# A change to a kernel

A Trainium2 kernel in raw Bass. Each change is traced through the code before it is run; then its result is given, and at the end why.

## The inputs

From the reference program:

~~~python
D_MODEL = 1024
BATCH = 1
SEQ = 256
DEPTH = 2
M_HEADS = 4
M_HEAD_DIM = 128
M_WIDTH = M_HEADS * M_HEAD_DIM
M_CONV = 4
M_CHUNK = 128
M_INIT = -1e30
ROPE_DIM = 64
ROPE_THETA = 10000.0
S_HEADS = 8
S_HEAD_DIM = ROPE_DIM
S_WIDTH = S_HEADS * S_HEAD_DIM
S_KV_RANK = 256
IDX_HEADS = 4
IDX_DIM = ROPE_DIM
IDX_TOPK_MAX = 256
S_QBLOCK = 64
DA_HEADS = 4
DA_HEAD_DIM = ROPE_DIM
DA_V_DIM = 2 * DA_HEAD_DIM
DA_WIDTH = DA_HEADS * DA_V_DIM
DA_QBLOCK = 128
N_BRANCH = 3
BRANCH_WIDTH = 512
FF_DIM = ((8 * D_MODEL + 3 * 256 - 1) // (3 * 256)) * 256
EPS = 1e-6
_SEG_SIZES = (
    2 * M_WIDTH,
    M_WIDTH,
    M_WIDTH,
    2 * M_HEADS,
    S_WIDTH,
    S_KV_RANK,
    IDX_HEADS * IDX_DIM,
    IDX_DIM,
    IDX_HEADS,
    2 * DA_HEADS * DA_HEAD_DIM,
    2 * DA_HEADS * DA_HEAD_DIM,
    DA_WIDTH,
    N_BRANCH * D_MODEL,
)
IN_COLS = sum(_SEG_SIZES)
RET_HEADS = 4
RET_QK_DIM = D_MODEL // RET_HEADS
RET_V_DIM = 2 * RET_QK_DIM
RET_V_TOTAL = RET_HEADS * RET_V_DIM
def setup_inputs(seed=0):
    out = dict(first_inputs(seed))
    for name, value in second_inputs(seed + 1).items():
        if name != "x":
            out[name + "_2"] = value
    return out
def setup_inputs(seed=0):
    import zlib
    import numpy as np
    out = dict(_drawn_inputs(seed))
    spreads = {}
    factors = {'b_gate': 2.691,
     'dsa_kv_norm_g': 3.349,
     'dsa_q_norm_g': 3.19,
     'dsa_k_norm_g': 8.0,
     'norm_ffn0_2': 3.4,
     'norm_final_2': 22.844,
     'norm_mix0_2': 4.488,
     'norm_mix1_2': 8.0,
     'norm_ffn1_2': 64.0}
    for name, (base, spread) in spreads.items():
        noise = np.random.default_rng([zlib.crc32(name.encode()), seed]).standard_normal(out[name].shape)
        drawn = base * np.exp(spread * noise) if base else spread * noise
        out[name] = __import__('jax').numpy.asarray(drawn.astype(out[name].dtype))
    for name, factor in factors.items():
        out[name] = (out[name] * factor).astype(out[name].dtype)
    return out
~~~

## The kernel

This version passes the check below. Parts that the changes do not touch are left out, as marked.

~~~python
import math
from contextlib import ExitStack
import numpy as np
import concourse.bass as bass
from concourse import mybir
F32 = mybir.dt.float32
F32R = mybir.dt.float32r
I32 = mybir.dt.int32
ALU = mybir.AluOpType
ACT = mybir.ActivationFunctionType
AX = mybir.AxisListType
P = 128
D = 1024
KT = D // P
SEQ = 256
TT = SEQ // P
DEPTH = 2
HALF = 512
# ... lines 19 to 28 left out
C_SQ, C_CKV, C_IQ, C_IK, C_IW, C_DQ, C_DK, C_DV, C_G = 2056, 2568, 2824, 3080, 3144, 3148, 3660, 4172, 4684
IN_COLS = 7756
FF1 = 2816
RH = 4
D_FF = 3584
NE = 8
UNIT = 2048
RING = 6
SPLITS = 4
HALVES = 4
LAYER_HALVES = DEPTH * KT
EARLY = 4
PARAMS = 6
GROUPS = D_FF // HALF
# ... lines 43 to 55 left out
G_MIX, G_FFN, G_CB, G_CW, G_MN, G_KV, G_DO = 0, 16, 32, 48, 112, 120, 124
G_ROWS_A = 126
G_MIX0, G_FFN0, G_MIX1, G_FFN1, G_CW2 = 126, 134, 142, 150, 158
# ... lines 59 to 61 left out
        self.name, self.sem = name, sem
        self.marked, self.seen = 0, {}
    def tick(self, n=1):
        self.marked += n
        return n
class Engine:
    def __init__(self, eng, name, points):
        self.eng, self.name = eng, name
        self.points, self.at_point = points, {}
    def next(self, sig, n=1):
        sig.seen[self.name] = sig.seen.get(self.name, 0) + n
        return sig.seen[self.name]
    def latest(self, sig):
        return sig.marked
    def point(self, name, sig):
        i = self.at_point[name, sig.name] = self.at_point.get((name, sig.name), -1) + 1
        return self.points[name][i][sig.name]
def build(nc, a, out):
    ctx = ExitStack()
    with ctx:
        def sb(name, shape, dt=F32):
            return ctx.enter_context(nc.sbuf_tensor(name, shape, dt))
# ... lines 84 to 98 left out
            ybuf_tmp_high = room.enter_context(nc.sbuf_tensor("ybuf_tmp_high", [P, 3 * 4 * SEQ + 4 * HALF], F32R))
        ybuf = sb("ybuf", [P, 3 * 4 * SEQ])
# ... lines 101 to 103 left out
        tmp = sb("tmp", [P, 4, HALF])
# ... lines 105 to 107 left out
        xsum = sb("xsum", [P, 4, TT])
        xhalf = sb("xhalf", [P, 2, TT])
# ... lines 110 to 127 left out
            oT_high = room.enter_context(nc.sbuf_tensor("oT_high", [P, 2 * KT, SEQ], F32R))
        xs = sb("xs", [P, TT, D])
        xnT = sb("xnT", [P, KT, SEQ])
        kv = xs
        with ExitStack() as mixers:
            def mx(name, shape):
                return mixers.enter_context(nc.sbuf_tensor(name, shape, F32))
# ... lines 135 to 141 left out
            pbuf = mx("pbuf", [P, 6, HALF])
# ... lines 143 to 145 left out
            pT = mx("pT", [P, 2, HALF])
            yb = mx("yb", [P, TT, HALF])
        with ExitStack() as ffns:
            def fx(name, shape, dt=F32R):
                return ffns.enter_context(nc.sbuf_tensor(name, shape, dt))
# ... lines 151 to 158 stand in the diff
        def overlay(name, skip, shape, dt=F32):
            with ExitStack() as room:
                if skip:
                    room.enter_context(nc.sbuf_tensor(name + "_skip", [P, skip // 4], F32))
# ... lines 163 to 168 stand in the diff
        oT_low = overlay("oT_low", 56 * K, [P, 2 * KT, SEQ], F32R)
        rv = overlay("ret_v", 72 * K, [P, TT, 4 * HALF])
        yparts = overlay("yparts", 56 * K, [P, 2, KT, SEQ], F32R)
        cC = overlay("conv_c", 72 * K, [P, KT, SEQ])
        cu = overlay("conv_u", 80 * K, [P, KT, SEQ])
        bank = [ctx.enter_context(nc.psum_tensor(f"bank{i}", [P, HALF], F32)) for i in range(8)]
        zt = z[:, :].rearrange("p (t c) -> p t c", t=TT)
        def zc(tt, col, n):
            return zt[:, tt, col - C_O:col - C_O + n]
# ... lines 178 to 183 left out
        putT = ckvT
        ysb = xnT[:, :, :].rearrange("p (s k) t -> p s (k t)", s=2)
# ... lines 186 to 197 left out
        for_act = signal("bank_for_act")
        for_dve = signal("bank_for_dve")
        act_freed = signal("act_emptied")
        dve_freed = signal("dve_emptied")
# ... lines 202 to 206 left out
        x_low = signal("inputs_low")
# ... lines 208 to 215 left out
        xs_act = signal("xs_by_act")
        xs_dve = signal("xs_by_dve")
# ... lines 218 to 228 left out
        diff_dve = signal("differential_weights")
        yb_dve = signal("branch_token_major")
        mrg_dve = signal("merged")
# ... lines 232 to 241 left out
        late = signal("second_tables_loaded")
# ... lines 243 to 245 left out
        unit_of_half, half_read, half_free = [], [], []
# ... lines 247 to 273 left out
        groups1 = [(512 * i, 512) for i in range(5)] + [(2560, 256)]
        groups2 = [(512 * i, 512) for i in range(7)]
        def units_of(groups):
            return sum(2 * group_units(i, groups)[0] + group_units(i, groups)[1] for i in range(len(groups) + 1))
        layer_splits = units_of(groups1)
        dense_splits = DEPTH * layer_splits + units_of(groups2)
# ... lines 280 to 286 stand in the diff
            li = min(m // layer_splits, DEPTH)
# ... lines 288 to 292 left out
        def _(eng):
# ... lines 294 to 303 left out
            def take(shape):
                n = issued[0]
                issued[0] += 1
                eng.wait_ge(loaded[n % RING].sem, 16 * (n // RING + 1))
                return place(n, shape)
# ... lines 309 to 330 left out
            def half_done(ins=None, sig=None):
                if ins is not None:
                    ins.then_inc(used.sem, used.tick())
                half_read.append((sig or used, (sig or used).marked))
            def free_bank(b):
                for sig, token in last.pop(b, []):
                    eng.wait_ge(sig.sem, token)
            def fill(pool):
                i = turn.get(pool, 0)
                turn[pool] = i + 1
                b = pool[i % len(pool)]
                free_bank(b)
                return b
            def hand(ins, b, who):
                sig, banks = (for_act, act_banks) if who == "act" else (for_dve, dve_banks)
                ins.then_inc(sig.sem, sig.tick())
                banks.append(b)
# ... lines 348 to 353 stand in the diff
                points.setdefault(name, []).append(
                    {act_freed.name: for_act.marked, dve_freed.name: for_dve.marked})
# ... lines 356 to 363 left out
            def mm3(o, l, r, first, final):
                mm(o, l(0), r(0), first, False)
                mm(o, l(0), r(1), False, False)
                return mm(o, l(1), r(0), False, final)
            def transposes(src_of, n_src, who, pool=ALL, rows=P):
                b = fill(pool)
                for i in range(n_src):
                    ins = nc.tensor.transpose(bank[b][:, i * P:i * P + rows], src_of(i), ident[0:rows, 0:rows])
                hand(ins, b, who)
                last_bank[0] = b
            def filler(products):
                if products:
                    b = fill(LOW)
                    for _ in range(products):
                        mm(bank[b][:, :], ident, const[:, 0:HALF], True, True)
            def norm_transposes(late=False, idle=(0, 0)):
# ... lines 380 to 383 left out
                src = x if late else xs
                for kp in range(4):
                    if late and kp % 2 == 0:
                        eng.wait_ge(dve_freed.sem, half_added[kp // 2])
                    transposes(lambda i: src[:, i % 2, (2 * kp + i // 2) * P:(2 * kp + i // 2 + 1) * P], 4,
                               "act" if kp % 2 == 0 else "dve")
                filler(idle[1])
# ... lines 391 to 410 stand in the diff
                if k == KT - 1:
# ... lines 412 to 424 left out
            def chunk_split(who):
# ... lines 426 to 433 left out
                hand(ins[1], b[0], who)
# ... lines 435 to 457 stand in the diff
                eng.wait_ge(act_freed.sem, pe.point("xnT", act_freed))
                eng.wait_ge(dve_freed.sem, pe.point("xnT", dve_freed))
# ... lines 460 to 488 left out
            def tiles(body, big):
                if big is None:
                    body(1)
                else:
# ... lines 493 to 499 stand in the diff
                    w = take_split(shape)
                    def body(tt):
                        c = slice(tt * P, (tt + 1) * P)
                        ins = []
                        for k in range(first, first + shape[0]):
                            input_ready(k)
# ... lines 506 to 512 stand in the diff
                hand(ins[0], b[1], who)
# ... lines 514 to 516 left out
            def turn_hidden(n, big=None):
                eng.wait_ge(dve_freed.sem, pe.point("up", dve_freed))
                b = [fill(LOW), fill(LOW)]
                def body(tt):
                    return [nc.tensor.transpose(bank[b[tt]][:, f * P:(f + 1) * P],
                                                hb[:, tt, f * P:(f + 1) * P], ident) for f in range(n // P)]
# ... lines 523 to 529 left out
            def down_split(n, first, ends, big=None, units=(0, 1)):
                eng.wait_ge(hidden_low.sem, hidden_at[0])
                for u in units[:n // 256]:
                    w = take_split((2, 1024))
                    def body(tt):
                        c = slice(tt * P, (tt + 1) * P)
                        return [mm3(bank[4 + 2 * tt + h][:, :], lambda i: hidden(i, ends)[:, f, c],
                                    lambda i: w[i][:, f % 2, h * HALF:(h + 1) * HALF],
                                    first and f == 0, ends and f == n // P - 1)
                                for f in (2 * u, 2 * u + 1) for h in range(2)]
                    ins = tiles(body, big)
                    if not ends or u < n // 256 - 1:
                        ins[-1].then_inc(used.sem, used.tick())
# ... lines 543 to 550 stand in the diff
            def before_last(n, n_last, big=None):
                down_split(n, False, False, big, units=(0,))
                turn_hidden(n_last, big)
# ... lines 554 to 567 stand in the diff
                down_split(groups[-1][1], False, True)
# ... lines 569 to 575 left out
            def layer(li):
# ... lines 577 to 585 left out
                def gate_tiles(branch):
                    for i in range(2):
                        yield from chunk_tiles(512, bias=6 * li + 2 * branch + i)
                    point("gates")
                def gates(branch):
                    for _ in gate_tiles(branch):
                        pass
# ... lines 593 to 647 left out
                def turn_branch():
                    for half in range(2):
# ... lines 650 to 660 stand in the diff
# ... lines 661 to 685 left out
                    eng.wait_ge(act_freed.sem, pe.point("pT", act_freed))
# ... lines 687 to 695 left out
                eng.wait_ge(dve_freed.sem, pe.point("dsa", dve_freed))
# ... lines 697 to 700 left out
                gates(0)
# ... lines 702 to 740 stand in the diff
                b = fill(ALL)
# ... lines 742 to 760 left out
            def mlstm_values():
                eng.wait_ge(act_freed.sem, pe.point("v", act_freed))
                for h in range(4):
                    eng.wait_ge(dve_freed.sem, pe.point("weights", dve_freed))
# ... lines 765 to 768 left out
                    hand(ins, b, "dve")
# ... lines 770 to 776 stand in the diff
# ... lines 777 to 791 left out
            for h in range(RH):
                eng.wait_ge(dve_freed.sem, pe.point("ret_w", dve_freed))
# ... lines 794 to 797 left out
                mm(bank[b][:, :], rw[:, h, P:SEQ], rv[:, 0, h * HALF:(h + 1) * HALF], True, False)
# ... lines 799 to 808 stand in the diff
                chunk_split("act")
                point("ret_g")
                turn_o(h - 1)
# ... lines 812 to 826 stand in the diff
                    point("conv2 " + part)
# ... lines 828 to 834 stand in the diff
            b = fill(ALL)
# ... lines 836 to 872 left out
            def turn_put():
                b = fill((4, 5, 6, 7))
                for s in range(2):
# ... lines 876 to 887 stand in the diff
                    return mm(bank[b][:, :], putT[:, s, tt * P:(tt + 1) * P], ysb[:, s, h * HALF:(h + 1) * HALF], **kw)
                with eng.If(big):
                    for out in outs:
                        product(1, out, first=True, final=False)
                        product(0, out, first=False, final=True).then_inc(for_dve.sem, 1)
# ... lines 893 to 929 left out
        def _(eng):
# ... lines 931 to 933 left out
            def A(out, in_, func, **kw):
                return nc.scalar.activation(out, in_, func, **kw)
            def take():
                eng.wait_ge(for_act.sem, act.next(for_act))
                nth[0] += 1
                return bank[act_banks[nth[0] - 1]]
            def copy(dst, n=HALF, view=None, scale=1.0):
                b = take()
                ins = A(dst, b[:, 0:n] if view is None else view(b), ACT.Copy, scale=scale)
                return ins.then_inc(act_freed.sem, act_freed.tick())
            def roots(o, i):
                eng.wait_ge(mean_sq.sem, act.next(mean_sq))
                A(o, i, ACT.Sqrt).then_inc(root.sem, root.tick())
            def evac_features(gain, dst, pairs):
                for kp in pairs:
                    b = take()
                    for j in range(2):
                        k = 2 * kp + j
                        g = 1.0 if gain is None else gcol[:, gain + k:gain + k + 1]
                        ins = A(dst[:, k, :], b[:, j * SEQ:(j + 1) * SEQ], ACT.Copy, scale=g)
# ... lines 954 to 970 stand in the diff
                        ins = A(dst[:, 0, k, :], b[:, j * SEQ:(j + 1) * SEQ], ACT.Copy,
                                scale=gcol[:, gain + k:gain + k + 1])
                    ins.then_inc(act_freed.sem, act_freed.tick())
            nth_half = [0]
            def half_highs(count):
# ... lines 976 to 1011 left out
            def hidden_high(n, late):
# ... lines 1013 to 1020 stand in the diff
                        hidden_high(groups[i - 1][1], i == len(groups))
                    if i < len(groups):
                        gated(groups[i][1], normed=False)
# ... lines 1024 to 1043 stand in the diff
                for c in range(4):
                    copy(cpad[:, 2 * c:2 * c + 2, 3:SEQ + 3], view=lambda b: b[:, :].rearrange("p (f t) -> p f t", f=2))
                def z_evac(col, n, func=ACT.Copy):
                    for tt in range(TT):
                        b = take()
                        A(zc(tt, col, n), b[:, 0:n], func).then_inc(act_freed.sem, act_freed.tick())
                def gates(branch):
                    for i in range(2):
                        z_evac(C_G + (2 * branch + i) * HALF, HALF, ACT.Sigmoid)
# ... lines 1053 to 1110 left out
                for h in range(M_HEADS):
                    eng.wait_ge(dve_freed.sem, act.point("exponents", dve_freed))
# ... lines 1113 to 1117 left out
                roots(hsum[:, 2, kY:kY + 8], hsum[:, 1, kY:kY + 8])
# ... lines 1119 to 1127 stand in the diff
                    ins = A(yT[:, 2, 2 * half:2 * half + 2, :].rearrange("p f t -> p (f t)"), b[:, :], ACT.Copy,
# ... lines 1129 to 1143 stand in the diff
                for r in (0, 32):
# ... lines 1145 to 1147 left out
                A(lam[:, 1, :], lam[:, 0, :], ACT.Exp).then_inc(lam_act.sem, lam_act.tick())
# ... lines 1149 to 1181 left out
                o_highs()
# ... lines 1183 to 1190 stand in the diff
            for c in range(4):
# ... lines 1192 to 1216 left out
        def _(eng):
# ... lines 1218 to 1220 left out
            def take():
                eng.wait_ge(for_dve.sem, dve.next(for_dve))
                nth[0] += 1
                return bank[dve_banks[nth[0] - 1]]
# ... lines 1225 to 1244 left out
            def evac_features(gain):
                for kp in (1, 3):
# ... lines 1247 to 1254 left out
                    ins.then_inc(dve_freed.sem, dve_freed.tick())
            BY_TILE = ((0, 0), (0, 1), (1, 0), (1, 1))
            BY_HALF = ((0, 0), (1, 0), (0, 1), (1, 1))
            def norm(gain, evacuate=None):
                norm_inverse()
# ... lines 1260 to 1267 stand in the diff
                    for j in range(2):
# ... lines 1269 to 1272 left out
                    ins.then_inc(x_low.sem, 1)
            def weights_low(units):
                for _ in range(units):
                    n, m = unit_of_split[nth_split[0]], nth_split[0]
                    nth_split[0] += 1
                    sig, value = high_of(m)
                    eng.wait_ge(sig.sem, value)
                    V.tensor_tensor(split[:, split_place(m), 1, :], ring[:, n % RING, :],
                                    split[:, split_place(m), 0, :].bitcast(F32),
                                    ALU.subtract).then_inc(low_made.sem, low_made.tick())
            nth_half = [0]
            def half_lows(count):
                for _ in range(count):
# ... lines 1286 to 1288 left out
                    high, low = place_half(h, by_column)
# ... lines 1290 to 1296 left out
            def turned_low(kp):
# ... lines 1298 to 1304 stand in the diff
                    b = take()
                    o = x[:, tt, h * HALF:(h + 1) * HALF]
# ... lines 1307 to 1312 stand in the diff
                    b = take()
# ... lines 1314 to 1338 left out
                        hidden_product(groups[i][1], normed=False)
# ... lines 1340 to 1370 stand in the diff
                then(V.tensor_tensor(sq, src, src, ALU.mult))
# ... lines 1372 to 1537 left out
            def layer(li):
# ... lines 1539 to 1608 left out
                for tt in range(TT):
                    b = take()
                    ins = V.tensor_tensor(heads(yb[:, tt, :], 8), heads(b[:, :], 8), bc(psum_row[:, 1, 8 * tt:8 * tt + 8], HD),
                                          ALU.mult)
# ... lines 1613 to 1620 stand in the diff
                            if first:
                                emptied(V.tensor_tensor(m, b[:, :], g, ALU.mult))
                            else:
                                t = tmp[:, 2 * (tt % 2) + h, :]
                                emptied(V.tensor_tensor(t, b[:, :], g, ALU.mult))
# ... lines 1626 to 1632 stand in the diff
# ... lines 1633 to 1636 left out
                for n in range(8):
# ... lines 1638 to 1646 left out
                    if n in (3, 5, 7):
                        ins.then_inc(diff_dve.sem, diff_dve.tick())
                for tt in range(TT):
                    b = take()
                    V.tensor_copy(yb[:, tt, :], b[:, :]).then_inc(dve_freed.sem, dve_freed.tick())
                eng.wait_ge(dve_freed.sem, dve.latest(dve_freed))
# ... lines 1653 to 1669 stand in the diff
# ... lines 1670 to 1713 left out
                    eng.wait_ge(act_freed.sem, dve.point("input", act_freed))
# ... lines 1715 to 1725 left out
            half_lows(4)
# ... lines 1727 to 1734 stand in the diff
            add_to_x(BY_TILE[2:] + BY_TILE[:2])
# ... lines 1736 to 1805 left out
            def picks(e):
                for tt in range(TT):
                    s, g = (route[:, i, tt, e:e + 1] for i in range(2))
                    V.tensor_scalar(pick[:, tt, :], iota, s, None, ALU.is_equal)
                    ins = V.tensor_scalar(pickg[:, tt, :], iota, s, g, ALU.is_equal, ALU.mult)
                ins.then_inc(pick_dve.sem, pick_dve.tick())
# ... lines 1812 to 1892 left out
                def gates(branch):
                    for i in range(2):
                        columns(w_in, C_G + (2 * branch + i) * HALF)
# ... lines 1896 to 1940 left out
    for tt in range(TT):
# ... lines 1942 to 1986 left out
~~~

## The check

Each version is built for the chip and then run in the instruction-level simulator with its race detector on. The run must end, and the outputs must be finite and agree with the reference within bounds. A version can fail by a data race, a semaphore race, a deadlock, NaN or inf, wrong values, a read of memory that it has not written, or a refusal by the build. The simulator fills memory that was never written with NaN and refuses most reads of bytes that still belong to an earlier tile.

## Change 1, to the kernel above

~~~diff
--- before.py
+++ after.py
@@ -151,8 +151,8 @@
             parts = fx("parts", [P, 2, KT + 4, SEQ])
             split = fx("split", [P, SPLITS, 2, UNIT])
         late_halves = [oT_high[:, KT:2 * KT, :].rearrange("p k t -> p (k t)"), ybuf_tmp_high[:, 0:UNIT],
-                       oT_high[:, 0:KT, :].rearrange("p k t -> p (k t)"),
-                       ybuf_tmp_high[:, 3 * 4 * SEQ:3 * 4 * SEQ + UNIT]]
+                       ybuf_tmp_high[:, 3 * 4 * SEQ:3 * 4 * SEQ + UNIT],
+                       oT_high[:, 0:KT, :].rearrange("p k t -> p (k t)")]
         late_hidden = [oT_high[:, KT + 4 * i:KT + 4 * i + 4, :] for i in range(2)]
         def hidden(i, late):
             return late_hidden[i] if late else parts[:, i, KT:KT + 4, :]
@@ -163,6 +163,7 @@
                 return room.enter_context(nc.sbuf_tensor(name, shape, dt))
         K = 1024
         xparts = overlay("xparts", 0, [P, 2, KT, SEQ], F32R)
+        merged_parts = [overlay("merged_high", 4 * K, [P, KT, SEQ], F32R), overlay("merged_low", 16 * K, [P, KT, SEQ], F32R)]
         halves = overlay("halves", 24 * K, [P, HALVES, 2, UNIT // 2], F32R)
         rw = overlay("ret_weights", 16 * K, [P, RH, 384])
         rg = overlay("ret_gate", 56 * K, [P, RH, TT, HALF])
@@ -280,7 +281,7 @@
         def split_place(m):
             if m < DEPTH * layer_splits:
                 return m % SPLITS
-            return (m - (DEPTH * layer_splits if m < dense_splits else dense_splits) + SPLITS - 1) % SPLITS
+            return (3, 2, 0, 1)[(m - (DEPTH * layer_splits if m < dense_splits else dense_splits)) % SPLITS]
         def high_of(m):
             if m >= dense_splits:
                 return high_act, EARLY * DEPTH + m - dense_splits + 1
@@ -348,6 +349,7 @@
                 last[b] = [(act_freed if who == "act" else dve_freed, sig.marked)]
             ALL = tuple(range(8))
             LOW = (0, 1, 2, 3)
+            HIGH = (4, 5, 6, 7)
             def mm(o, l, r, first, final, **kw):
                 return nc.tensor.matmul(o, l, r, start=first, stop=final, **kw)
             def point(name):
@@ -391,20 +393,23 @@
             def give_low(b):
                 last[b].append((x_low, x_low.marked + x_low.tick()))
                 low_banks.append(b)
-            def input_split(late=False, idle=(0, 0)):
-                filler(idle[0])
-                if not late:
-                    eng.wait_ge(xs_act.sem, pe.next(xs_act))
-                    eng.wait_ge(xs_dve.sem, pe.next(xs_dve))
-                src = x if late else xs
-                for kp in range(4):
-                    if late and kp % 2 == 0:
-                        eng.wait_ge(dve_freed.sem, half_added[kp // 2])
-                    transposes(lambda i: src[:, i % 2, (2 * kp + i // 2) * P:(2 * kp + i // 2 + 1) * P], 4, "act")
+            def turn_input(src, pairs, pool=ALL):
+                for kp in pairs:
+                    transposes(lambda i: src[:, i % 2, (2 * kp + i // 2) * P:(2 * kp + i // 2 + 1) * P], 4, "act", pool)
                     point("input")
                     give_low(last_bank[0])
-                filler(idle[1])
+            def input_split():
+                filler(5)
+                eng.wait_ge(xs_act.sem, pe.next(xs_act))
+                eng.wait_ge(xs_dve.sem, pe.next(xs_dve))
+                turn_input(xs, range(4))
+                filler(1)
                 inputs_at[0] = x_low.marked - 3
+            def turn_residual(h):
+                eng.wait_ge(dve_freed.sem, half_added[h])
+                turn_input(x, (2 * h, 2 * h + 1), HIGH)
+                if h == 0:
+                    inputs_at[0] = x_low.marked - 1
             def input_ready(k):
                 if inputs_at[0] and k % 2 == 0:
                     eng.wait_ge(x_low.sem, inputs_at[0] + k // 2)
@@ -435,23 +440,31 @@
                 hand(ins[3], b[1], who)
                 half_done(sig=for_act)
             def to_x_split(lhs, ntile, ready, name="out"):
-                bs = [fill(ALL) for _ in range(4)]
-                for k in range(ntile):
+                bs = [fill(LOW) for _ in range(4)]
+                def product(k, w, h, tt):
+                    return mm3(bank[bs[2 * h + tt]][:, :], lambda i: lhs(i, k, tt),
+                               lambda i: w[i][:, h * HALF:(h + 1) * HALF], k == 0, k == ntile - 1)
+                for k in range(ntile - 2):
                     ready(k)
                     w = take_half(k % 2, False)
-                    for h in range(2):
+                    half_done([product(k, w, h, tt) for h in range(2) for tt in range(TT)][-1])
+                w = {}
+                for k in (ntile - 2, ntile - 1):
+                    ready(k)
+                    w[k] = take_half(k % 2, False)
+                for h in range(2):
+                    for k in (ntile - 2, ntile - 1):
+                        if name != "routed" and (h, k) == (1, ntile - 1):
+                            turn_residual(0)
                         for tt in range(TT):
-                            ins = mm3(bank[bs[2 * tt + h]][:, :], lambda i: lhs(i, k, tt),
-                                      lambda i: w[i][:, h * HALF:(h + 1) * HALF], k == 0, k == ntile - 1)
+                            ins = product(k, w[k], h, tt)
                             if k == ntile - 1:
-                                hand(ins, bs[2 * tt + h], "dve")
+                                hand(ins, bs[2 * h + tt], "dve")
                                 point("x")
-                        if k == ntile - 1:
-                            half_added[h] = for_dve.marked
-                    if k < ntile - 1:
-                        half_done(ins)
-                    else:
-                        half_done(sig=for_dve)
+                        if (h, k) == (1, ntile - 2):
+                            half_done(ins)
+                    half_added[h] = for_dve.marked
+                half_done(sig=for_dve)
                 point(name)
             def xnT_wait():
                 point("xnT")
@@ -493,7 +506,7 @@
                     with eng.If(big):
                         body(1)
                 return body(0)
-            def gate_or_up(n, who, big=None):
+            def gate_or_up(n, who, big=None, between=None):
                 b = [fill(LOW), fill(LOW)]
                 shape = (4, 512) if n == 512 else (8, 256)
                 for first in range(0, KT, shape[0]):
@@ -506,7 +519,12 @@
                             ins.append(mm3(bank[b[tt]][:, 0:n], lambda i: parts[:, i, k, c],
                                            lambda i: w[i][:, k - first, :], k == 0, k == KT - 1))
                         return ins
-                    ins = tiles(body, big)
+                    if between is not None and first == 0:
+                        body(1)
+                        between()
+                        ins = body(0)
+                    else:
+                        ins = tiles(body, big)
                     if first + shape[0] < KT:
                         ins[-1].then_inc(used.sem, used.tick())
                         split_done(used, 1)
@@ -543,8 +561,8 @@
                         split_done(used, 1)
                 if ends:
                     who = "dve" if big is None else "act"
-                    for i, b, w in ((0, 6, "dve"), (1, 7, "dve"), (2, 4, who), (3, 5, who)):
-                        hand(ins[i], b, w)
+                    for i, b in ((0, 6), (1, 7), (2, 4), (3, 5)):
+                        hand(ins[i], b, who)
                         if big is None:
                             point("x")
                     split_done(for_dve if big is None else for_act, 1)
@@ -554,14 +572,15 @@
                 down_split(n, False, False, big, units=(1,))
                 hidden_at[0] = hidden_low.marked
             def ffn(groups):
-                for b in (4, 5, 6, 7):
-                    free_bank(b)
                 for i, (_, n) in enumerate(groups):
                     if i:
                         turn_hidden(groups[i - 1][1])
                         hidden_at[0] = hidden_low.marked
-                    gate_or_up(n, "act")
+                    gate_or_up(n, "act", between=None if i else lambda: turn_residual(1))
                     gate_or_up(n, "dve")
+                    if i == 1:
+                        for b in HIGH:
+                            free_bank(b)
                     if 0 < i < len(groups) - 1:
                         down_split(groups[i - 1][1], i == 1, False)
                 before_last(groups[-2][1], groups[-1][1])
@@ -650,11 +669,16 @@
                         transposes(lambda i: yb[:, i % 2, (2 * half + i // 2) * P:(2 * half + i // 2 + 1) * P], 4,
                                    "act")
                     point("branch")
+                def turn_merged(h):
+                    eng.wait_ge(mrg_dve.sem, pe.next(mrg_dve))
+                    turn_input(xs, (2 * h, 2 * h + 1), HIGH if h else ALL)
                 def branch(br):
                     eng.wait_ge(act_freed.sem, pe.point("branch", act_freed))
                     views = [take((2, 1024)), take((2, 1024))]
-                    for tt in range(TT):
-                        for h in range(2):
+                    for h in range(2):
+                        for tt in range(TT):
+                            if br == 2 and (h, tt) == (1, 1):
+                                turn_merged(0)
                             b = fill(ALL)
                             for k in range(4):
                                 ins = mm(bank[b][:, :], yT[:, br, k, tt * P:(tt + 1) * P],
@@ -702,39 +726,46 @@
                 eng.wait_ge(yb_dve.sem, pe.next(yb_dve))
                 turn_branch()
                 head_scores(2)
-                gates(2)
+                between = gate_tiles(2)
+                for _ in range(3):
+                    next(between)
+                steps = [(0, 0), (1, 0), (1, 1)]
+                def turn_diff(tt, jj):
+                    eng.wait_ge(diff_dve.sem, pe.next(diff_dve))
+                    transposes(lambda i: pbuf[:, 2 * (tt + jj), i * P:(i + 1) * P], 4, "act")
+                    point("pT")
+                turn_diff(*steps[0])
+                next(between)
+                next(between, None)
                 half_free.append((for_act, for_act.marked))
                 eng.wait_ge(act_freed.sem, pe.point("dv", act_freed))
-                for tt in range(TT):
-                    bo = fill(ALL)
-                    for jj in range(tt + 1):
-                        eng.wait_ge(diff_dve.sem, pe.next(diff_dve))
-                        transposes(lambda i: pbuf[:, 2 * (tt + jj), i * P:(i + 1) * P], 4, "act")
-                        point("pT")
-                        eng.wait_ge(act_freed.sem, pe.point("pT", act_freed))
-                        for i in range(4):
-                            h = i if tt == 0 else 2 * jj + i // 2
-                            s = 0 if tt == 0 else i % 2
-                            ins = mm(bank[bo][:, h * P:(h + 1) * P], pT[:, (tt + jj) % 2, i * P:(i + 1) * P],
-                                     zc(s, C_DV + h * P, P), s == 0, s == tt)
-                    hand(ins, bo, "dve")
+                for n, (tt, jj) in enumerate(steps):
+                    if n < 2:
+                        turn_diff(*steps[n + 1])
+                    if jj == 0:
+                        bo = fill(ALL)
+                    eng.wait_ge(act_freed.sem, pe.point("pT", act_freed))
+                    for i in range(4):
+                        h = i if tt == 0 else 2 * jj + i // 2
+                        s = 0 if tt == 0 else i % 2
+                        ins = mm(bank[bo][:, h * P:(h + 1) * P], pT[:, (tt + jj) % 2, i * P:(i + 1) * P],
+                                 zc(s, C_DV + h * P, P), s == 0, s == tt)
+                    if jj == tt:
+                        hand(ins, bo, "dve")
                 branch(0)
                 half_free.append((for_dve, for_dve.marked))
                 eng.wait_ge(yb_dve.sem, pe.next(yb_dve))
                 turn_branch()
                 branch(2)
-                eng.wait_ge(mrg_dve.sem, pe.next(mrg_dve))
-                for kp in range(4):
-                    transposes(lambda i: xs[:, i % 2, (2 * kp + i // 2) * P:(2 * kp + i // 2 + 1) * P], 4, "act")
-                    point("input")
-                    give_low(last_bank[0])
-                half_free.extend([(for_act, for_act.marked), (mrg_dve, li + 1)])
-                merged_at = x_low.marked - 3
+                half_free.append((mrg_dve, 2 * li + 2))
+                merged_at = x_low.marked - 1
                 def merged_ready(k):
+                    if k == 1:
+                        turn_merged(1)
+                        half_free.append((for_act, for_act.marked))
                     if k % 2 == 0:
                         eng.wait_ge(x_low.sem, merged_at + k // 2)
-                to_x_split(lambda i, k, tt: xparts[:, i, k, tt * P:(tt + 1) * P], KT, merged_ready)
-                input_split(late=True)
+                to_x_split(lambda i, k, tt: merged_parts[i][:, k, tt * P:(tt + 1) * P], KT, merged_ready)
                 ffn(groups1)
             def mlstm_weights():
                 eng.wait_ge(row_dve.sem, pe.next(row_dve))
@@ -770,7 +801,7 @@
             for li in range(DEPTH):
                 layer(li)
             new_stage()
-            input_split(idle=(5, 1))
+            input_split()
             for _ in range(8):
                 feature_split("dve")
             chunk_split("act")
@@ -799,10 +830,10 @@
                 ins = mm(bank[b][:, :], rw[:, h, SEQ:384], rv[:, 1, h * HALF:(h + 1) * HALF], False, True)
                 hand(ins, b, "act")
             point("ret_o")
-            def turn_o(h):
+            def turn_o(h, pool=ALL):
                 eng.wait_ge(rets_dve.sem, pe.next(rets_dve))
                 for fp in (2 * h, 2 * h + 1):
-                    transposes(lambda i: rv[:, i % 2, (2 * fp + i // 2) * P:(2 * fp + i // 2 + 1) * P], 4, "act")
+                    transposes(lambda i: rv[:, i % 2, (2 * fp + i // 2) * P:(2 * fp + i // 2 + 1) * P], 4, "act", pool)
                     point("input")
                     give_low(last_bank[0])
             for h in range(1, RH):
@@ -812,15 +843,14 @@
             o_at = x_low.marked - 2 * (RH - 1) + 1
             def o_ready(k):
                 if k == 4:
-                    turn_o(RH - 1)
+                    turn_o(RH - 1, HIGH)
                     point("o turned")
                 if k % 2 == 0:
                     eng.wait_ge(x_low.sem, o_at + k // 2)
             to_x_split(lambda i, k, tt: (oT_high, oT_low)[i][:, k, tt * P:(tt + 1) * P], 2 * KT, o_ready, "mixed")
-            input_split(late=True)
             ffn(groups2)
             new_stage()
-            input_split(idle=(5, 1))
+            input_split()
             for part, who in (("C", "act"), ("h", "dve"), ("B", "dve")):
                 for _ in range(4):
                     feature_split(who)
@@ -828,7 +858,7 @@
             def y_ready(k):
                 if k % 2 == 0:
                     eng.wait_ge(y_low.sem, k // 2 + 1)
-            to_x_split(lambda i, k, tt: yparts[:, i, k, tt * P:(tt + 1) * P], KT, y_ready)
+            to_x_split(lambda i, k, tt: yparts[:, i, k, tt * P:(tt + 1) * P], KT, y_ready, "routed")
             norm_transposes(late=True)
             xnT_wait()
             eng.wait_ge(params.sem, 16 * PARAMS)
@@ -876,12 +906,11 @@
                     for tt in range(TT):
                         ins = nc.tensor.transpose(bank[b][:, s * SEQ + tt * P:s * SEQ + (tt + 1) * P],
                                                   pickg[:, tt, s * P:(s + 1) * P], ident)
-                hand(ins, b, "dve")
+                hand(ins, b, "act")
                 point("put")
             def combine(big, ends=False):
                 eng.wait_ge(act_freed.sem, pe.point("y", act_freed))
-                eng.wait_ge(dve_freed.sem, pe.point("y", dve_freed))
-                eng.wait_ge(dve_freed.sem, pe.point("put", dve_freed))
+                eng.wait_ge(act_freed.sem, pe.point("put", act_freed))
                 outs = [(fill((4, 5, 6, 7)), tt, h) for tt in range(TT) for h in range(2)]
                 def product(s, out, **kw):
                     b, tt, h = out
@@ -954,17 +983,20 @@
                     ins.then_inc(act_freed.sem, act_freed.tick())
             BY_TILE = ((0, 0), (0, 1), (1, 0), (1, 1))
             BY_HALF = ((0, 0), (1, 0), (0, 1), (1, 1))
-            def norm_root(order=BY_TILE):
+            def square(order):
                 for tt, h in order:
                     if points_x[0]:
                         eng.wait_ge(dve_freed.sem, act.point("x", dve_freed))
                     c = slice(h * HALF, (h + 1) * HALF)
-                    ins = A(xs[:, tt, c], x[:, tt, c], ACT.Square, accum_out=xhalf[:, h, tt:tt + 1])
+                    unread = tmp[:, 2 * h + tt, :] if order is BY_HALF else xs[:, tt, c]
+                    ins = A(unread, x[:, tt, c], ACT.Square, accum_out=xhalf[:, h, tt:tt + 1])
                 points_x[0] = True
                 ins.then_inc(squares.sem, squares.tick())
+            def norm_root(order=BY_TILE):
+                square(order)
                 roots(xsum[:, 2, :], xsum[:, 1, :])
-            def highs(gain, dst=parts):
-                for kp in range(4):
+            def highs(gain, dst=parts, pairs=range(4)):
+                for kp in pairs:
                     b = take()
                     for j in range(2):
                         k = 2 * kp + j
@@ -1013,8 +1045,11 @@
                 for tt in (1, 0):
                     copy(hidden(0, late)[:, 0:n // P, tt * P:(tt + 1) * P],
                          view=lambda b: b[:, 0:n].rearrange("p (f t) -> p f t", t=P))
-            def ffn_act(groups):
-                norm_root(BY_HALF)
+            def ffn_act(groups, gain):
+                highs(gain, pairs=(0, 1))
+                square(BY_HALF)
+                highs(gain, pairs=(2, 3))
+                roots(xsum[:, 2, :], xsum[:, 1, :])
                 eng.wait_ge(rstd_dve.sem, act.next(rstd_dve))
                 for i in range(len(groups) + 1):
                     if i:
@@ -1024,20 +1059,22 @@
             def experts_act():
                 for e in range(NE):
                     for i in range(GROUPS):
-                        if i:
-                            expert_high(2)
+                        expert_high(2)
                         gated(HALF)
                         if i + 1 < GROUPS:
-                            expert_high(4)
+                            expert_high(4 if i else 2)
                         else:
                             expert_high(3 if e + 1 < NE else 2)
                         hidden_high(HALF, i == GROUPS - 1)
+                        if i == 0:
+                            copy(putT.rearrange("p s t -> p (s t)"))
                     if e + 1 < NE:
                         highs(G_FFN1)
                         expert_high(3)
-                    bs = [take(), take()]
-                    for h in range(2):
-                        A(ysb[:, 0, h * HALF:(h + 1) * HALF], bs[h][:, :],
+                    bs = [take() for _ in range(4)]
+                    for i, b in enumerate(bs):
+                        h = i % 2
+                        A(ysb[:, 1 - i // 2, h * HALF:(h + 1) * HALF], b[:, :],
                           ACT.Copy).then_inc(act_freed.sem, act_freed.tick())
             def layer(li):
                 norm(G_MIX + 8 * li, order=BY_TILE[2:] + BY_TILE[:2] if li else BY_TILE)
@@ -1119,9 +1156,17 @@
                 gates(0)
                 evac_features(G_MN + 4 * li, yT[:, 0, :, :], (0, 1))
                 exps()
-                gates(2)
+                def last_gates(tts, i):
+                    for tt in tts:
+                        b = take()
+                        A(zc(tt, C_G + (4 + i) * HALF, HALF), b[:, :],
+                          ACT.Sigmoid).then_inc(act_freed.sem, act_freed.tick())
+                last_gates((0, 1), 0)
+                last_gates((0,), 1)
                 for j in range(3):
                     copy(pT[:, j % 2, :])
+                    if j == 0:
+                        last_gates((1,), 1)
                 roots(hsum[:, 2, kY:kY + 8], hsum[:, 1, kY:kY + 8])
                 for half in range(2):
                     b = take()
@@ -1129,15 +1174,15 @@
                             scale=dgain[:, li:li + 1])
                     ins.then_inc(act_freed.sem, act_freed.tick())
                 half_highs(2)
-                for kp in range(4):
-                    copy(xparts[:, 0, 2 * kp:2 * kp + 2, :].rearrange("p f t -> p (f t)"))
-                half_highs(2)
+                for h in range(2):
+                    for kp in (2 * h, 2 * h + 1):
+                        copy(merged_parts[0][:, 2 * kp:2 * kp + 2, :].rearrange("p f t -> p (f t)"))
+                    half_highs(1)
                 for _ in range(EARLY):
                     half_highs(1)
                     expert_high(1, layer_splits * li)
                 nth_split[0] += layer_splits - EARLY
-                highs(G_FFN + 8 * li)
-                ffn_act(groups1)
+                ffn_act(groups1, G_FFN + 8 * li)
             def setup():
                 eng.wait_ge(params.sem, 16 * PARAMS)
                 eng.wait_ge(setup_dve.sem, act.next(setup_dve))
@@ -1183,8 +1228,7 @@
             half_highs(4)
             o_highs()
             half_highs(8)
-            highs(G_FFN0)
-            ffn_act(groups2)
+            ffn_act(groups2, G_FFN0)
             nth_split[0] += units_of(groups2)
             half_highs(2)
             norm(G_MIX1, input_highs, BY_TILE[2:] + BY_TILE[:2])
@@ -1260,8 +1304,8 @@
                 V.tensor_scalar(xs[:, 0, :], x[:, 0, :], xsum[:, 3, 0:1], None,
                                 ALU.mult).then_inc(xs_dve.sem, xs_dve.tick())
                 (evacuate or evac_features)(gain)
-            def lows(gain, dst=parts):
-                for kp in range(4):
+            def lows(gain, dst=parts, pairs=range(4)):
+                for kp in pairs:
                     eng.wait_ge(act_freed.sem, dve.point("input", act_freed))
                     b = bank[low_banks[nth_low[0]]]
                     nth_low[0] += 1
@@ -1298,7 +1342,7 @@
                 eng.wait_ge(act_freed.sem, dve.point("input", act_freed))
                 b = bank[low_banks[nth_low[0]]]
                 nth_low[0] += 1
-                high, low = (xparts[:, i, 2 * kp:2 * kp + 2, :].rearrange("p f t -> p (f t)") for i in range(2))
+                high, low = (merged_parts[i][:, 2 * kp:2 * kp + 2, :].rearrange("p f t -> p (f t)") for i in range(2))
                 V.tensor_tensor(low, b[:, :], high.bitcast(F32), ALU.subtract).then_inc(x_low.sem, 1)
             def add_to_x(order=BY_TILE):
                 for tt, h in order:
@@ -1307,6 +1351,10 @@
                     ins = V.tensor_tensor(o, b[:, :], o, ALU.add)
                     ins.then_inc(dve_freed.sem, dve_freed.tick())
                 eng.wait_ge(dve_freed.sem, dve.latest(dve_freed))
+            def to_ffn(gain):
+                for h in range(2):
+                    add_to_x(BY_HALF[2 * h:2 * h + 2])
+                    lows(gain, pairs=(2 * h, 2 * h + 1))
             def hidden_product(n, normed=True):
                 eng.wait_ge(act_freed.sem, dve.point("gate", act_freed))
                 for tt in (1, 0):
@@ -1340,31 +1388,21 @@
             def experts_dve():
                 for e in range(NE):
                     for i in range(GROUPS):
-                        if i:
-                            weights_low(2)
-                        weights_low(1)
+                        weights_low(3 if i else 2)
                         hidden_product(HALF)
                         if i == 0 and e:
                             add_to_x()
                         weights_low(1)
-                        if i + 1 < GROUPS or e + 1 < NE:
+                        if i and (i + 1 < GROUPS or e + 1 < NE):
                             weights_low(1)
                         hidden_lows(HALF, i == GROUPS - 1)
-                        if i == 0:
-                            b = take()
-                            V.tensor_copy(putT.rearrange("p s t -> p (s t)"),
-                                          b[:, :]).then_inc(dve_freed.sem, dve_freed.tick())
-                            if e + 1 < NE:
-                                picks(e + 1)
+                        if i == 0 and e + 1 < NE:
+                            picks(e + 1)
                         if i + 1 < GROUPS:
                             weights_low(1)
                     if e + 1 < NE:
                         lows(G_FFN1)
                         weights_low(3)
-                    eng.wait_ge(for_act.sem, dve.point("y", act_freed))
-                    for h in range(2):
-                        b = take()
-                        V.tensor_copy(ysb[:, 1, h * HALF:(h + 1) * HALF], b[:, :]).then_inc(dve_freed.sem, dve_freed.tick())
                 add_to_x()
             def heads_sum(src, n_heads, width, o):
                 sq = tmp[:, 0, 0:n_heads * width].rearrange("p (h d) -> p h d", h=n_heads)
@@ -1613,8 +1651,11 @@
                     ins.then_inc(dve_freed.sem, dve_freed.tick())
                 def merge(br, first):
                     eng.wait_ge(act_freed.sem, dve.point("gates", act_freed))
-                    for tt in range(TT):
-                        for h in range(2):
+                    for h in range(2):
+                        for tt in range(TT):
+                            if br == 2 and (h, tt) == (1, 1):
+                                turned_low(0)
+                                turned_low(1)
                             b = take()
                             g = zc(tt, C_G + br * D + h * HALF, HALF)
                             m = xs[:, tt, h * HALF:(h + 1) * HALF]
@@ -1626,7 +1667,8 @@
                                 ins = V.tensor_tensor(m, m, t, ALU.add)
                                 if br == 0:
                                     then(ins)
-                    return ins if not first else None
+                                elif tt == TT - 1:
+                                    ins.then_inc(mrg_dve.sem, mrg_dve.tick())
                 mlstm_weights()
                 merge(1, True)
                 mlstm_values()
@@ -1653,17 +1695,15 @@
                 out_norm().then_inc(yb_dve.sem, yb_dve.tick())
                 merge(0, False)
                 half_lows(2)
-                ins = merge(2, False)
-                ins.then_inc(mrg_dve.sem, mrg_dve.tick())
-                for kp in range(4):
-                    turned_low(kp)
-                    if kp in (1, 3):
-                        half_lows(1)
+                merge(2, False)
+                half_lows(1)
+                turned_low(2)
+                turned_low(3)
+                half_lows(1)
                 for _ in range(4):
                     half_lows(1)
                     weights_low(1)
-                add_to_x(BY_HALF)
-                lows(G_FFN + 8 * li)
+                to_ffn(G_FFN + 8 * li)
                 norm_inverse()
                 ffn_dve(groups1, EARLY)
                 add_to_x(BY_TILE[2:] + BY_TILE[:2])
@@ -1727,8 +1767,7 @@
             o_lows(RH - 1)
             half_lows(8)
             weights_low(1)
-            add_to_x(BY_HALF)
-            lows(G_FFN0)
+            to_ffn(G_FFN0)
             weights_low(1)
             norm_inverse()
             ffn_dve(groups2, 2)
~~~

### Trace

1. Hunks in order.
- `late_halves` swaps entries 2 and 3: the `tmp` piece becomes index 2, the lower `oT_high` index 3.
- `merged_parts` is new: high at 4K..12K, low at 16K..24K.
- `split_place` changes from 3,0,1,2 to 3,2,0,1 for late splits.
- `HIGH` is added. `turn_input` and `turn_residual` replace late `input_split`.
- `to_x_split` uses LOW banks and takes the last two halves together.
- `gate_or_up` gains `between`. The final `down_split` hands all four banks to one engine. `ffn` frees HIGH at i == 1.
- `branch` and `merge` go h-outer, with `turn_merged(0)` inside branch 2.
- Differential transposes are issued one step ahead, and `half_free` entries change.
- `turn_o` gets a pool, and the routed projection gets the name "routed".
- `turn_put` is handed to ACT. ACT copies all of `ysb` and `putT`.
- ACT splits `square` from `norm_root` and squares into `tmp`. DVE gains `to_ffn`. Expert split counts are regrouped on both engines.

2. Merged operands against `parts`. `parts` is [P,2,12,256] at 4 bytes: high features 0..8K, high hidden 8..12K, low features 12..20K, low hidden 20..24K. `turn_residual(0)` is issued before product (h=1, k=7), so ACT and DVE may write features 0..3 while that product reads. Those writes are 0..4K and 12..16K. Product 7 reads merged high 11..12K and merged low 23..24K. They are disjoint. Features 4..7 (4..8K and 16..20K) are written only after `turn_residual(1)`, which follows product 7 on PE. The Trainium skill (TensorE) says matmuls complete in program order, so those writes are ordered.

3. Does `tmp` still hold weights when ACT squares into it? Half 6 is `late_halves[2]`, now `tmp`, if halves 4..7 of a layer use that list in order; `place_half` is left out. PE runs k=6 h=0, k=7 h=0, k=6 h=1, then `turn_residual(0)`, then k=7 h=1. ACT's `square` follows `highs(gain, pairs=(0, 1))`, which takes banks from those transposes, so every read of half 6 has finished. Half 7 is in `oT_high`. The swap is what makes this hold. DVE's last `tmp` read in merge is ordered before ACT's half 6 by `mrg_dve`.

4. `mrg_dve` counts. DVE increments at br 2, tt=1, once per h: two per layer. PE waits with `pe.next` in `turn_merged(0)` and `turn_merged(1)`, giving 1,2 then 3,4. `half_free.append((mrg_dve, 2 * li + 2))` gives 2 and 4. ACT's half 2 follows copies kp 0,1 and waits for the full merge. DVE reaches it after `turned_low(0)` and `(1)`, which need only those copies. No cycle.

5. `x_low`. With M marked before, `turn_merged(0)` makes M+2 and `merged_at` = M+1. k=0 waits M+1 and k=2 waits M+2. At k=1 `turn_merged(1)` makes M+4, so k=4 waits M+3 and k=6 waits M+4. DVE order is lows 0,1, merge (1,1), lows 2,3. `turn_residual(0)` sets marked-1 likewise: gate k=0,2 wait its two increments, k=4,6 those of `turn_residual(1)`, issued in `between` before them. Counts agree.

6. Is there a cycle around `turn_residual`? PE waits `half_added[0]`. DVE adds (0,0),(1,0), the order in which banks `bs[2 * h + tt]` were handed. DVE then waits for ACT highs 0,1, which need only the transposes. PE issues h=1 and the gate's `body(1)`, whose LOW banks are those of h=0, already added. `turn_residual(1)` waits the h=1 adds, and ACT squares need the same adds. All progress. In `between`, the first chunk is tt=1 then tt=0, in different banks from the HIGH transposes, so no accumulation bits are cleared. Banks 4..7 are freed at i == 1, before the first down product.

7. Squares: `BY_HALF` matches the order of `point("x")`: h0tt0, h0tt1, h1tt0, h1tt1. DVE reuses `tmp` only after the norm exchange through `squares`.

8. Branch order. PE and DVE both loop h then tt. `turn_merged(0)` sits before (1,1) on PE and `turned_low(0)`, `(1)` before (1,1) on DVE. The transposes read `xs` columns 0..511, both tiles merged. ACT takes kp 0,1, half 2, then kp 2,3, matching PE.

9. Differential steps (0,0),(1,0),(1,1) read `pbuf` 0,2,4 and use `pT` 0,1,0. The third transpose is issued after the first product, so ACT's overwrite of `pT` 0 follows that product. PE's order of three gate tiles, one transpose, the fourth tile matches ACT's `last_gates((0, 1), 0)`, `last_gates((0,), 1)`, copy, `last_gates((1,), 1)`, given one yield per tile. `bo` is filled at jj == 0 and handed at jj == tt. Each head's group closes before the next start in the bank.

10. Expert counts. ACT at i=0: 2+2=4, as before. Middle groups: 2+4. Last: 2+3 and 3. DVE: i=0 2+1+1=4; middle 3+1+1+1=6; last 3+1+1 and 3. Totals per expert are 42 on both. The extra two highs before `gated` reuse slots that the gate products release on PE without ACT's help, so no cycle.

11. `ysb`: hands are banks 6,7,4,5. ACT writes `ysb[:, 1 - i // 2]`, so tt=1 lands in 1 and tt=0 in 0. Combine waits `act_freed` for "y", so dropping the DVE wait is matched. `putT` is copied by ACT in full, and combine waits "put" on `act_freed`. ACT must meet the put bank after the two hidden banks. The PE lines that place `turn_put` are left out; its old DVE place after `hidden_lows` agrees with the new ACT place but does not prove it. Fixed banks 4..7 and the rotated pool meet only through `free_bank`.

12. `split_place`. The second late split now goes to slot 2 (56..72K), which holds `oT_low` or `yparts`. Is it written before the projection ends? The writer's waits are left out. `point(name)` "mixed" at the end of `to_x_split` would cover it. The renaming to "routed" drops a third "out" point, and any readers of it are left out too. Neither shows a failure.

13. The riskiest new access is the early write of `parts` and `tmp` during the last projection product. It closes by the 4K and 16K offsets and by placing `turn_residual(0)` after k=6, h=1. The remaining doubt lies in left-out waits for the split slots, the "out" point and the put order. No printed line gives a fault, so the version should pass.

Verdict before the run: it passes the check (chance of passing: 77 in 100).

### Result

The version failed with a data race.

~~~text
RaceCondition: Single-core race (core 0)
WRITE(ybuf) without proper synchronization with prior op READ(ybuf) which is PE instruction #6118, but this WRITE is only synchronized with PE instructions through #6117.
Prior Instruction I-7330 :  PE Matmult wait:S[dve_emptied]>=187 out=[dt.float32@bank6_set:[[512, 128], [1, 128]]] in=[dt.float32@const_set+256:[[1472, 128], [1, 128]], dt.float32@ybuf_set+512:[[3072, 128], [1, 128]]] start_tensor_calc=True stop_tensor_calc=True is_transpose=True tile_size=(128, 128) tile_position=(0, 0) 
Current Instruction I-24168 : DVE TensorScalarPtr out=[dt.float32@ybuf_set+512:[[3072, 128], [1, 256]]] in=[dt.float32@const_set+1152:[[1472, 128], [1, 256]], dt.float32@route_set+1:[[36, 128], [1, 1]], dt.float32@route_set+19:[[36, 128], [1, 1]]] op0=AluOpType.is_equal reverse0=False op1=AluOpType.mult reverse1=False apply_transpose=False is_tensor_scalar_addr=False is_scalar_tensor_tensor=False is_tensor_tensor_scan=False negate_second_output=False 
  Fil
~~~

## Trying a fix

The read is PE's transpose out of `ybuf` +512 into bank6; the write is DVE's `TensorScalarPtr` with `is_equal` and `mult`, on the same bytes. These fit `turn_put`, which reads `pickg`, and `picks(e + 1)`, which rewrites it. The wait for `dve_emptied` 187 is the transpose's own. The message is cut after the line of DVE's write. Before the change DVE took the put bank before `picks(e + 1)`, so the wait on `for_dve` covered the transposes. Now `hand(ins, b, "act")` moves that take to ACT, and DVE's removed `take()` leaves it ordered only through #6117, one short of #6118. A repair must order DVE after the transposes; it need not wait for ACT's copy. `for_act` at the "put" count does that; the removed "y" wait used the same form, and its banks are now ACT's.

~~~diff
--- before.py
+++ after.py
@@ -1398,4 +1398,5 @@
                         hidden_lows(HALF, i == GROUPS - 1)
                         if i == 0 and e + 1 < NE:
+                            eng.wait_ge(for_act.sem, dve.point("put", act_freed))
                             picks(e + 1)
                         if i + 1 < GROUPS:
~~~

`point("put")` follows the hand, so its `for_act` count includes the last put transpose, and each rewrite of `pickg` comes after all four. DVE uses seven of the eight points, in expert order. The wait stands where DVE formerly took the same bank, after the same three low splits, so a new deadlock is unlikely. Later `for_act` increments come from PE in order. A second fault in left-out split or point code remains the main risk. Chance of passing: 83 in 100.

The patched version passed the check.

The run confirms that the added wait orders `picks(e + 1)` after the put transposes and that no second fault shows; the patched version was not run on a chip. The patch cures the fault at the least order: DVE waits for PE's hand, not for ACT's copy of `putT`. The copies of `putT` and `ysb` remain with ACT, so the change keeps its aim. The lines that place `pickg` in `ybuf` and that call `turn_put` are left out; the operations in the message and the passing patch bear out the reading. The run tests the hunks together, so it does not prove each of them alone.

## Why change 1 failed

A read by one engine holds back a later write by another only through a wait that counts an increment ordered after the read. Before the change, `hand(ins, b, "dve")` and DVE's `take()` supplied that wait as a side effect of copying `putT`.

The Trainium skill's overview says that engines run in parallel and synchronize only through semaphores. A chip could transpose partly new picks and scatter expert rows wrongly; the harm depends on timing.

The trace in hindsight. Step 11 went wrong. It treated the move of the put bank only as a question of producer and consumer: "`putT` is copied by ACT in full, and combine waits "put" on `act_freed`", plus the order of banks on ACT. It did not ask what else the removed `take()` protected. The diff prints `picks(e + 1)` directly after that block, the printed body of `picks` writes `pickg`, and the printed transposes in `turn_put` read it. Step 10 counted splits for DVE but did not ask what `picks` still waited for.

Step 10's "Totals per expert are 42 on both" is also too wide. An expert that is not the last has 4 + 5 × 6 + 5 + 3 = 42 on each engine; the last has 4 + 30 + 4 = 38 on each.

Step 13 named another access as the riskiest. Its "No printed line gives a fault" was wrong, since the diff showed the only printed wait between the put transposes and the next `picks` being removed.

To carry over. When a bank is handed to another engine and the old engine's `take()` is removed, check every later access by the old engine that the wait ordered after earlier PE instructions, not only the consumer of the result. Here it was a write to an operand that they read. The access is safe if another wait, direct or through a third engine, still orders it.
